# A change to a kernel

A Trainium2 kernel in raw Bass. Each change is traced through the code before it is run; then its result is given, and at the end why.

## The inputs

From the reference program:

~~~python
D_MODEL = 1024
BATCH = 1
SEQ = 512
DEPTH = 1
N_GROUPS = 4
GROUP_WIDTH = D_MODEL // N_GROUPS
HEAD_DIM = 64
GROUP_HEADS = GROUP_WIDTH // HEAD_DIM
CONV_CH = GROUP_WIDTH
CONV_WIDTH = 3
NSA_HEADS = GROUP_HEADS
CMP_LEN = 32
CMP_STRIDE = 16
SLC_LEN = 64
N_SLC = 16
WINDOW = 512
CMP_HIDDEN = GROUP_WIDTH
MLA_HEADS = GROUP_HEADS
Q_LORA = 3 * GROUP_WIDTH // 4
KV_LORA = GROUP_WIDTH // 2
NOPE_DIM = HEAD_DIM
ROPE_DIM = HEAD_DIM // 2
V_DIM = HEAD_DIM
ROPE_THETA = 10000.0
SB_HEADS = GROUP_HEADS
N_BUCKETS = 32
MAX_DISTANCE = 128
D_FF = 4 * D_MODEL
Q_BLOCK = 128
EPS = 1e-6
A_SIZES = [CONV_CH] * 3
NSA_SIZES = [NSA_HEADS * HEAD_DIM] + [HEAD_DIM] * 6 + [3 * NSA_HEADS]
MLA_SIZES = [Q_LORA, KV_LORA, ROPE_DIM]
SB_SIZES = [SB_HEADS * HEAD_DIM] * 3
IN_SIZES = A_SIZES + NSA_SIZES + MLA_SIZES + SB_SIZES
IN_COLS = sum(IN_SIZES)
f32 = jnp.float32
MEM_LEN = 256
HG_HEADS = 4
HG_KEY_DIM = 128
HG_VAL_DIM = 128
HG_KW = HG_HEADS * HG_KEY_DIM
HG_CHUNK = 64
def setup_inputs(seed=0):
    out = dict(first_inputs(seed))
    for name, value in second_inputs(seed + 1).items():
        if name != "x":
            out[name + "_2"] = value
    return out
def setup_inputs(seed=0):
    import zlib
    import numpy as np
    out = dict(_drawn_inputs(seed))
    spreads = {}
    factors = {'conv_b': 6.658,
     'nsa_q_norm': 8.0,
     'nsa_k_norm': 8.0,
     'mla_q_a_norm': 7.111,
     'mla_kv_norm': 5.164,
     'mla_q_norm': 7.855,
     'mla_k_norm': 7.165,
     'out_norm_w': 3.592,
     'norm2_w': 3.543,
     'norm_mix_2': 8.0,
     'lower_bounds_2': 8.0,
     'hg_norm_2': 8.0,
     'attn_sink_2': 8.0,
     'norm_mem_2': 8.0,
     'norm_mem_kv_2': 8.0,
     'norm_ffn_2': 20.468,
     'conv_b_2': 56.433,
     'final_norm_2': 8.039}
    for name, (base, spread) in spreads.items():
        noise = np.random.default_rng([zlib.crc32(name.encode()), seed]).standard_normal(out[name].shape)
        drawn = base * np.exp(spread * noise) if base else spread * noise
        out[name] = __import__('jax').numpy.asarray(drawn.astype(out[name].dtype))
    for name, factor in factors.items():
        out[name] = (out[name] * factor).astype(out[name].dtype)
    return out
~~~

## The kernel

This version passes the check below. Parts that the changes do not touch are left out, as marked.

~~~python
import math
from contextlib import ExitStack
import numpy as np
import concourse.bass as bass
from concourse import mybir
ALU = mybir.AluOpType
ACT = mybir.ActivationFunctionType
AX_X = mybir.AxisListType.X
F32 = mybir.dt.float32
F32R = mybir.dt.float32r
I32 = mybir.dt.int32
U32 = mybir.dt.uint32
P = 128
S = 512
D = 1024
TT = S // P
# ... lines 17 to 22 left out
PAIRS = 2
PART = 1024
N_CMP = 31
# ... lines 26 to 32 left out
def make_consts():
# ... lines 34 to 38 left out
    row, col = np.arange(P)[:, None], np.arange(P)[None, :]
# ... lines 40 to 75 left out
    at, where = 0, {}
# ... lines 77 to 93 left out
def two_blocks(nc, A, out):
    consts, where, _ = make_consts()
    ctx = ExitStack()
    with ctx:
# ... lines 98 to 101 left out
        SHARED = where["suffix"][0]
# ... lines 103 to 108 left out
        for names in (b1_names, b2_names):
            at = SHARED
# ... lines 111 to 120 left out
        col_at, at = {}, 0
# ... lines 122 to 124 left out
        def col(name, i=0, rows=slice(0, P)):
            return col_sb[rows, col_at[name] + i:col_at[name] + i + 1]
# ... lines 127 to 135 left out
        arena = sb("arena", 32 * S)
        strips = sb("strips", 4 * S)
        cmp_bias = sb("cmp_bias", 4 * S)
        sq = sb("sq", 4 * S)
# ... lines 140 to 144 left out
        prob = sb("prob", 2 * S)
        prob_t = sb("prob_t", 2 * S)
        small = sb("small", 64)
        def tile(buf, i, w=S):
            return buf[:, i * w:(i + 1) * w]
# ... lines 150 to 153 left out
        def ar(i, n=1):
            return arena[:, i * S:(i + n) * S]
        bank = [ctx.enter_context(nc.psum_tensor(f"bank{i}", [P, S], F32)) for i in range(8)]
        ident, ones, blk64 = const("ident"), const("ones"), const("blk64")
# ... lines 158 to 184 left out
        taken_dve = sem("taken_dve")
# ... lines 186 to 197 left out
        bias_out = sem("bias_out")
        bias_in = sem("bias_in")
        act_own = sem("act_own")
        dve_own = sem("dve_own")
# ... lines 202 to 205 left out
        blocks_out = sem("blocks_out")
# ... lines 207 to 228 left out
        def link(eng, who, ins):
            own[who][0] += 1
            ins.then_inc(own[who][1], 1)
            eng.wait_ge(own[who][1], own[who][0])
# ... lines 233 to 300 left out
        def part_list(i):
# ... lines 302 to 306 left out
            for cols, c0, src, *base in loads[i]:
                k, c = src.shape[1], src.shape[2]
                at = base[0] if base else 0
# ... lines 310 to 389 left out
        for kv in range(2):
# ... lines 391 to 471 left out
        for n, first in (("qr", 0), ("z", 2), ("v", 6), ("g", 8)):
            for h in range(8 if n == "z" else 4):
                split(f"{n}{h}", f"p{first + h // 2}", (h % 2) * P)
# ... lines 475 to 487 left out
        def taken(eng, name):
            n = tile_at[name]
            who = tiles[n][1]
            eng.wait_ge(taken_act if who == "act" else taken_dve, count(who, n + 1))
# ... lines 492 to 495 left out
        def filled(eng, name):
            eng.wait_ge(tile_filled, tile_at[name] + 1)
            return bank[bank_at[name]]
        def wait_released(eng, i):
            kind, value = released[i]
            eng.wait_ge({"tile": tile_filled, "split": w_split, "cmp": cmp_read}[kind], value)
# ... lines 502 to 510 left out
        def part(buf, name):
# ... lines 512 to 514 left out
            at = (pair_at[name] % PAIRS) * PART
            return buf[:, at:at + KT * cols].rearrange("p (k c) -> p k c", c=cols)
        next_part = {"act": 0, "pool": 0, "dve": w_part_at["wo0"]}
        def round_weights(eng, upto):
            while next_part["act"] <= w_part_at[upto]:
# ... lines 520 to 522 left out
                if name not in LAST_PARTS and pair_at[name] >= PAIRS:
# ... lines 524 to 526 left out
                    else:
                        filled(eng, last)
# ... lines 529 to 553 left out
                nc.gpsimd.tensor_tensor(part(w_low, name), raw_part(name), part(w_high, name).bitcast(F32),
                                        ALU.subtract).then_inc(w_split, 1)
                next_part["pool"] += 1
        AB, AV, AQ, KCVC, KSKW, KS2, KW2 = 0, 2, 4, 6, 7, 8, 9
# ... lines 558 to 568 stand in the diff
        blocks = ar(KCVC)
        misc = ar(MISC)
        hidden = misc[:, 0:128].rearrange("p (a n) -> p a n", n=32)
# ... lines 572 to 582 stand in the diff
            norms.append((src, lhs, rows, width, n, outs))
        lo, hi = slice(0, 64), slice(64, P)
        add_norm("cq", [ar(CQ), ar(CQ + 1)[lo]], [ones, ones[lo]], P, S, 192, [
            (ar(CQ), ar(CQ), col("qa"), (0, P)), (ar(CQ + 1)[lo], ar(CQ + 1)[lo], col("qa", 1, lo), (0, 64))])
# ... lines 587 to 600 stand in the diff
                if (t, h) == ("mq", 3):
                    add_out_norm(0)
# ... lines 603 to 610 stand in the diff
            add_norm(f"r{h}", [ar(h)], [ones], P, S, P, [(ar(h), ar(h), col("hgn", h), (0, P))])
        NORM_BANK = (4, 5)
        OUT_NORM_BANK = {"y1": 7, "y2": 7, "y3": 5}
        def norm_bank(name):
            return bank[OUT_NORM_BANK.get(name, NORM_BANK[norm_at[name] % 2])]
        def norm_squares(eng, name):
# ... lines 617 to 620 left out
            for i, a in enumerate(src):
                r0 = a.shape[0]
                last = nc.scalar.activation(sq[0:r0, (2 * (u % 2) + i) * S:(2 * (u % 2) + i) * S + w], a, ACT.Square)
            last.then_inc(nrm_sq, 1)
        def norm_sums(eng, name):
# ... lines 626 to 630 left out
            for i, a in enumerate(src):
                r0 = a.shape[0]
                at = (2 * (u % 2) + i) * S
                last = nc.tensor.matmul(norm_bank(name)[0:rows, 0:w], lhs[i], sq[0:r0, at:at + w],
# ... lines 635 to 654 left out
        def normed(eng, name):
            eng.wait_ge(nrm_out, norm_at[name] + 1)
        bigs, big_at, split_big_at = [], {}, {}
        def add_big(name, src, dst, gain, w=S):
# ... lines 659 to 673 left out
        def big_square(eng, name, k):
# ... lines 675 to 679 left out
            nc.scalar.activation(sq[:, (n % 2) * S:(n % 2) * S + w], src(k), ACT.Square).then_inc(big_sq, 1)
        def square_sum(eng, k):
            eng.wait_ge(big_sq, k + 1)
            nc.tensor.matmul(bank[BIG_BANK][:, :], ones, tile(sq, k % 2), start=k == 0, stop=k == 7).then_inc(big_add, 1)
# ... lines 684 to 687 left out
        def big_sum(eng, name):
            b = big_at[name]
            w = bigs[b][3]
            for k in range(8):
                n = 8 * b + k
                eng.wait_ge(big_sq, n + 1)
                s_k = sq[:, (n % 2) * S:(n % 2) * S + w]
# ... lines 695 to 731 left out
        def gained_high(eng, name, k, last_tile=None):
# ... lines 733 to 735 left out
            nc.scalar.activation(nt(k)[0], src(k), ACT.Copy, scale=col(gain, k)).then_inc(big_high, 1)
        def gained_low(eng, name, k):
# ... lines 738 to 740 left out
            nc.vector.scalar_tensor_tensor(low, src(k), col(gain, k), high.bitcast(F32), ALU.mult, ALU.subtract)\
                .then_inc(big_out, 1)
        LAST_TILES = ("wo7", "up31", "va", "mx7", "memo7", "u2_21")
        def nt_free(eng, name, k):
            if k == KT - 1:
                filled(eng, name)
# ... lines 747 to 751 left out
        def merge_at(m):
            return (ar(24), ar(25), ar(26), tile(prob, 0), tile(prob, 1), tile(prob_t, 0), tile(prob_t, 1),
                    tile(sq, 1))[m]
# ... lines 755 to 776 left out
        def round_hidden(eng, name, parts, n, before, up, ready=None, then=None):
# ... lines 778 to 792 left out
        units = []
        for hp in range(2):
            for h in (2 * hp, 2 * hp + 1):
                for qt in range(TT):
                    for kind in ("cmp", "slc", "win"):
                        units.append((kind, h, qt))
        N_NSA = len(units)
        for h in range(4):
            for qt in range(TT):
                units.append(("mla", h, qt))
        N_B1 = len(units)
        for h in range(8):
            for qt in range(TT):
                units.append(("gqa", h, qt))
        N_GQA = len(units)
        for h in range(4):
            for qt in range(TT):
                units.append(("mem", h, qt))
        N_ALL = len(units)
# ... lines 812 to 816 left out
        OUT_BANK = (5, 7)
        def score_bank(u):
            if units[u][0] == "mem":
                return bank[MEM_SCORE_BANK[u % 4]]
            return bank[(GQA_SCORE_BANK if units[u][0] == "gqa" else B1_SCORE_BANK)[u % 2]]
        def trans_bank(u):
            return bank[(GQA_TRANS_BANK if units[u][0] == "gqa" else TRANS_BANK)[u % 2]]
# ... lines 824 to 827 left out
        def key_tiles(u):
            kind, h, qt = units[u]
            if kind == "gqa":
                return list(range(max(0, qt - 1), min(TT - 1, qt + 1) + 1))
            if kind == "mem":
                return [0, 1]
            if kind == "cmp":
                return [0]
            return list(range(qt + 1))
        def width(u):
            return N_CMP if units[u][0] == "cmp" else P * len(key_tiles(u))
        def head_rows(h):
# ... lines 840 to 846 stand in the diff
                2 * h if kind == "mem" else h // 2)
        def scores(eng, u):
            kind, h, qt = units[u]
            if kind == "gqa":
                eng.wait_ge(score_sh, u - 1)
                if qt == 0 and h % 2 == 0:
                    eng.wait_ge(rope2, 2 + h // 2)
            elif kind == "mem":
                eng.wait_ge(exp_out, u - 3)
            elif u >= 2:
                eng.wait_ge(exp_out, u - 1)
# ... lines 858 to 869 stand in the diff
                k0 = key_tiles(u)[0] * P
                last = nc.tensor.matmul(b[:, 0:w], ar(QA + h // 2)[:, qs], ar(KA[2 * (h // 4) + h % 2])[:, k0:k0 + w],
                                        start=True, stop=True)
            else:
                for i in range(2):
                    last = nc.tensor.matmul(b[:, 0:w], ar(MEMQ + 2 * h + i)[:, qs], mem_k[:, 2 * h + i, :],
                                            start=i == 0, stop=i == 1)
# ... lines 877 to 884 stand in the diff
            b = score_bank(u)
            nm = nmax[:, u % 4:u % 4 + 1]
            eng.wait_ge(score_mm, u + 1)
            if u >= 4:
                eng.wait_ge(trans_mm, u - 3)
            if kind in ("cmp", "mem"):
# ... lines 891 to 893 left out
            if kind in ("slc", "win"):
                add = strips[:, h * S + (TT - 1 - qt) * P:(h + 1) * S]
            elif kind == "mla":
                add = const("causal")[:, (TT - 1 - qt) * P:S]
            else:
                k0 = (key_tiles(u)[0] - qt + 1) * P
                add = const("band")[:, k0:k0 + w]
            ins = nc.vector.tensor_tensor_reduce(prob_of(u), b[:, 0:w], add, -scale, NO_KEY, ALU.add, ALU.min, nm)
            if kind == "gqa":
# ... lines 903 to 905 left out
        def exps(eng, u):
            kind, h, qt = units[u]
            b = score_bank(u)
            nm, total = nmax[:, u % 4:u % 4 + 1], rsum[:, u % 4:u % 4 + 1]
            eng.wait_ge(score_sh, u + 1)
            if kind in ("cmp", "mem"):
                nc.scalar.activation(prob_of(u), b[:, 0:width(u)], ACT.Exp, bias=nm, scale=SCALE[kind],
                                     accum_out=total).then_inc(exp_out, 1)
                return
            if kind == "gqa":
                nc.scalar.activation(esink[:, u % 4:u % 4 + 1], sink_sb[:, h:h + 1], ACT.Exp, bias=nm)
            nc.scalar.activation(prob_of(u), prob_of(u), ACT.Exp, bias=nm, scale=-1.0,
                                 accum_out=total).then_inc(exp_out, 1)
        def normalise(eng, u):
            kind, h, qt = units[u]
            total, inv = rsum[:, u % 4:u % 4 + 1], rinv[:, u % 4:u % 4 + 1]
            eng.wait_ge(exp_out, u + 1)
            if kind == "cmp":
                link(eng, "dve", nc.vector.tensor_scalar(total, total, 1e-30, None, ALU.max))
            if kind == "gqa":
                link(eng, "dve", nc.vector.tensor_tensor(total, total, esink[:, u % 4:u % 4 + 1], ALU.add))
            link(eng, "dve", nc.vector.reciprocal(inv, total))
            if kind in ("cmp", "slc", "win"):
                g = 12 * qt + 3 * h + ("cmp", "slc", "win").index(kind)
                ins = nc.vector.tensor_scalar(prob_of(u), prob_of(u), inv, gates[:, g:g + 1], ALU.mult, ALU.mult)
            else:
                ins = nc.vector.tensor_scalar(prob_of(u), prob_of(u), inv, None, ALU.mult)
            ins.then_inc(prob_out, 1)
        def turn(eng, u):
            eng.wait_ge(prob_out, u + 1)
# ... lines 936 to 945 stand in the diff
        def copy_turned(eng, u):
# ... lines 947 to 955 stand in the diff
                nc.scalar.activation(dst, src, ACT.Copy).then_inc(trans_act, 1)
        def values(eng, u):
            kind, h, qt = units[u]
            copied(eng, u)
            g = out_group(u)
            if kind == "mem":
                if qt == 0:
                    eng.wait_ge(head_out, g)
                for m in range(2):
                    for i in range(2):
                        last = nc.tensor.matmul(
                            bank[OUT_BANK[m]][:, qt * P:(qt + 1) * P], mem_v[:, i, (2 * h + m) * P:(2 * h + m + 1) * P],
                            prob_t[:, (u % 2) * S + i * P:(u % 2) * S + (i + 1) * P], start=i == 0, stop=i == 1)
                last.then_inc(pv_mm, 1)
# ... lines 970 to 992 stand in the diff
            eng.wait_ge(pv_mm, u + 1)
            g = out_group(u)
            if units[u][0] == "mem":
                for m in range(2):
                    nc.scalar.activation(dst[m], bank[OUT_BANK[m]][:, :], ACT.Copy).then_inc(head_out, 1)
            else:
                nc.scalar.activation(dst, bank[OUT_BANK[g % 2]][:, :], ACT.Copy).then_inc(head_out, 1)
        def attend_pe(eng, u0, u1, ahead_by=3, between=None):
# ... lines 1001 to 1011 left out
        def attend_act(eng, u0, u1, pair_end, between=None):
# ... lines 1013 to 1025 left out
        def attend_dve_early(eng, u0, u1, between=None):
# ... lines 1027 to 1038 left out
        def attend_dve(eng, u0, u1, between=None):
# ... lines 1040 to 1051 left out
        def pair_end_b1(eng, u):
            kind, h, qt = units[u]
            if kind in ("win", "mla") and h % 2 == 1 and qt == TT - 1:
                take_heads(eng, u, yt(2 + h // 2 if kind == "win" else 4 + h // 2))
        ST_W = [S - kt * P for kt in range(TT)]
        ST_AT = [0, 512, 896, 1152]
        def stick(h, kt, which):
            at = (SZ * S) + (h % 2) * 2560 + which * 1280 + ST_AT[kt]
            return arena[:, at:at + ST_W[kt]]
        def stick_scores(eng, h, between=None):
            for kt in range(TT):
# ... lines 1063 to 1065 left out
                r = head_rows(h)
# ... lines 1067 to 1070 left out
        def stick_sums(eng, h, between):
            eng.wait_ge(sb_sp, 4 * h + 4)
            for kt in range(TT):
# ... lines 1074 to 1077 left out
                last = nc.tensor.matmul(b[:, 0:ST_W[kt]], const("suffix"), stick(h, kt, 1), start=True,
                                        stop=kt == TT - 1)
                for later in range(kt + 1, TT):
                    last = nc.tensor.matmul(b[:, (later - kt) * P:ST_W[kt]], ones, stick(h, later, 1), start=False,
                                            stop=later == TT - 1)
                last.then_inc(sb_c, 1)
                between(eng, kt)
        def stick_values(eng, h):
            for kt in range(TT):
                eng.wait_ge(sb_e, 4 * h + kt + 1)
                last = nc.tensor.matmul(bank[OUT_BANK[h // 2]][head_rows(h), kt * P:S],
                                        sv[:, kt, 64 * h:64 * h + 64], stick(h, kt, 0),
                                        start=kt == 0, stop=kt == TT - 1)
            last.then_inc(sb_o, 1)
        def stick_logs(eng, h):
            for kt in range(TT):
# ... lines 1094 to 1122 left out
        def take_stick(eng, hp):
            eng.wait_ge(sb_o, 2 * hp + 2)
            nc.scalar.activation(yt(6 + hp), bank[OUT_BANK[hp]][:, :], ACT.Copy).then_inc(head_out, 1)
        QH, FG, VR, GR, QA = 0, 4, 12, 16, 20
# ... lines 1127 to 1129 left out
        va_flat = ar(29, 3)[:, 0:5 * 64 * TT]
# ... lines 1131 to 1176 left out
        G_KEY = (ar(27), tile(cmp_bias, 3))
        G_SUM = (ar(28), acc[:, :])
        G_X = (ar(29), ar(30), tile(sq, 0), tile(sq, 2))
        N_X = len(G_X)
# ... lines 1181 to 1187 left out
        LEVELS = 7
# ... lines 1189 to 1234 left out
        def rec_end_mul(eng, g):
            eng.wait_ge(end_exp, g + 1)
            q, h = G_QUERY[g % 2], g // 2
            at = P - 1 if g % 2 == 0 else 0
# ... lines 1239 to 1306 left out
        def level_scores(eng, g, i):
            at = 8 * g + i
# ... lines 1309 to 1312 left out
            if at >= 2:
                eng.wait_ge(level_out, at - 1)
            for c in range(TT):
                cs = slice(c * P, (c + 1) * P)
                keys, qs = (G_X[(LEVELS * g + i - 1) % N_X],) * 2 if i else (G_KEY[g % 2], ar(QH + g // 2))
                last = nc.tensor.matmul(bank[at % 2][:, cs], keys[:, cs], qs[:, cs], start=True, stop=True)
            last.then_inc(level_mm, 1)
        def level_keep(eng, g, i):
            at = 8 * g + i
            eng.wait_ge(level_mm, at + 1)
            dst = G_SCORE[g % 2].rearrange("p (c t) -> p c t", t=P)
            src = bank[at % 2][:, :].rearrange("p (c t) -> p c t", t=P)
            if i == 0:
                if g >= 2:
                    eng.wait_ge(rec_mm, g // 2)
                ins = nc.vector.tensor_tensor(dst, src, ident.unsqueeze(1).to_broadcast([P, TT, P]), ALU.mult)
            else:
                eng.wait_ge(level_out, at)
                mask = const(f"lv{'fb'[g % 2]}{i - 1}").bitcast(U32).unsqueeze(1).to_broadcast([P, TT, P])
                ins = nc.vector.copy_predicated(dst, mask, src)
            ins.then_inc(level_out, 1)
        def rec_values(eng, h):
# ... lines 1335 to 1338 left out
            for c in range(TT):
                cs = slice(c * P, (c + 1) * P)
                terms = [(ar(VR + c)[:, h * P:(h + 1) * P], G_SCORE[d][:, cs]) for d in range(2)]
                for d in range(2):
                    i = c - 1 if d == 0 else TT - 2 - c
# ... lines 1344 to 1365 left out
        def mem_raw_pair(i):
            return ar((CQ, CQ + 1, CKV, KSKW)[i])
        def mem_raw(k):
            return mem_raw_pair(k // 2)[:, 256 * (k % 2):256 * (k % 2 + 1)]
        def mem_square(k):
            return ar(SQT, 4)[:, 256 * k:256 * (k + 1)]
        x_tok = ar(16, 8).rearrange("p (t d) -> p t d", d=D)
# ... lines 1373 to 1380 stand in the diff
            r = col_at[name] + i
            n, w = src.shape
            column_loads.append((row_stage[r % P:r % P + n, r // P, c0:c0 + w], src))
        def vector(name, v, i=0, c0=0):
# ... lines 1385 to 1391 left out
        for c0 in (0, 64):
            vector("qn", A["nsa_q_norm"][0], 0, c0)
            vector("kn0", A["nsa_k_norm"][0, 0], 0, c0)
            vector("kn12", A["nsa_k_norm"][0, 1 + c0 // 64], 0, c0)
        for kv in range(2):
            rows_of("pos", A["cmp_pos"][0, kv].rearrange("(j a) d -> j (a d)", a=2), 16 * kv)
# ... lines 1398 to 1439 left out
                    for dst, src in column_loads:
                        eng.dma_start(dst, src).then_inc(cols_in, 16)
                fetch(i)
            eng.wait_ge(out_done, 16 * 4)
# ... lines 1444 to 1450 stand in the diff
            eng.dma_start(const_sb[:, SHARED:SHARED + b1_cols],
                          A["consts"][:, SHARED:SHARED + b1_cols]).then_inc(const1_in, 16)
            for h in range(4):
                taken(eng, f"fwd{h}1")
                if h:
                    eng.wait_ge(bias_out, 32 * h)
                eng.dma_start(strip_dram[h].rearrange("(p y) -> p y", y=STRIP), stage_strip).then_inc(bias_out, 16)
                eng.dma_start(fwd_dram[h].rearrange("(p y) -> p y", y=FWD), stage_fwd).then_inc(bias_out, 16)
                split_weights(eng, ("kcvc", "n_q0", "n_q1", "a_c0")[h])
            eng.wait_ge(bias_out, 128)
            for h in range(4):
                eng.dma_start(
                    strips[:, h * S:(h + 1) * S],
# ... lines 1464 to 1470 stand in the diff
            for k in range(8):
                eng.wait_ge(mem_sq, k // 2 + 1)
                a = acc[:, 0:256]
# ... lines 1474 to 1496 left out
            nc.gpsimd.memset(small[:, 62:63], 0.0).then_inc(gqa_zero, 1)
# ... lines 1498 to 1515 left out
        def _(eng):
            eng.wait_ge(const_in, 16)
            def turn_input(k):
                eng.wait_ge(x_in[k // 4], 16)
                b = open_tile(eng, f"x{k}")
                for t in range(TT):
                    last = nc.tensor.transpose(b[:, t * P:(t + 1) * P], x_tok[:, t, k * P:(k + 1) * P], ident)
# ... lines 1523 to 1528 left out
            nc.tensor.transpose(bank[7][0:P, 0:KT], row_stage[0:KT, 0, :], ident[0:KT, 0:KT]).then_inc(cols_turned, 1)
# ... lines 1530 to 1557 left out
            def turn_tokens(eng, name, from_tile, src):
                taken(eng, from_tile)
                b = open_tile(eng, name)
                for t in range(TT):
                    last = nc.tensor.transpose(b[:, t * P:(t + 1) * P], src[:, t * P:(t + 1) * P], ident)
# ... lines 1563 to 1641 left out
            def features_and_compress(name, kv, half):
                if half == 0:
                    open_tile(eng, f"hid{kv}")
                    eng.wait_ge(blocks_out, kv + 1)
# ... lines 1646 to 1725 left out
            b = open_tile(eng, "kc")
# ... lines 1727 to 1736 left out
            b = open_tile(eng, "vc")
# ... lines 1738 to 1747 left out
            def mem_pair(eng, u):
# ... lines 1749 to 1758 left out
                for k in (k0, k0 + 1):
                    if is_key:
                        at = k * 256 + (u // 4 % 2) * P
# ... lines 1762 to 1836 left out
            def att_branch(m, k):
# ... lines 1838 to 1840 left out
                at = 256 * k + (m % 2) * P
# ... lines 1842 to 1862 left out
            for m in range(8):
# ... lines 1864 to 1867 left out
                for k in range(4):
                    at = 512 * k + (m % 4) * P
# ... lines 1870 to 1899 left out
        def _(eng):
            nc.scalar.preload_act_table_set("natural_log_exp_and_others")
            def take(name, dst, rows=P, w=S, func=ACT.Copy, scale=1.0, bias=0.0):
                b = filled(eng, name)
                nc.scalar.activation(dst, b[0:rows, 0:w], func, scale=scale, bias=bias).then_inc(taken_act, 1)
# ... lines 1905 to 2124 left out
            def pair_end_gqa(eng, u):
                _, h, qt = units[u]
# ... lines 2127 to 2171 left out
            def pair_end_mem(eng, u):
                _, h, qt = units[u]
# ... lines 2174 to 2204 left out
        def _(eng):
# ... lines 2206 to 2209 left out
            def take(name, dst, rows=P, w=S):
                b = filled(eng, name)
                nc.vector.tensor_copy(dst, b[0:rows, 0:w]).then_inc(taken_dve, 1)
            for k in range(4):
                take(f"x{k}", xt(k))
# ... lines 2215 to 2219 left out
            for k in range(4, 8):
                take(f"x{k}", xt(k))
# ... lines 2222 to 2231 left out
            def take_normed(name, dst, rows=P):
                b = filled(eng, name)
                nc.vector.tensor_tensor(dst, b[0:rows, :], in_rb[0:rows, :], ALU.mult).then_inc(taken_dve, 1)
            def take_query(name, dst):
                b = filled(eng, name)
                nc.vector.scalar_tensor_tensor(dst, b[:, :], 0.125, in_rb[:, :], ALU.mult, ALU.mult).then_inc(taken_dve, 1)
            def take_raw_pairs():
                b = filled(eng, "kcvc")
# ... lines 2240 to 2242 left out
                last.then_inc(taken_dve, 1)
            def take_bias(h, kind):
                if h:
                    eng.wait_ge(bias_out, 32 * h)
                dst, rows, w = {"strip": (stage_strip, P, STRIP // 2), "fwd": (stage_fwd, N_CMP, FWD // 2)}[kind]
                for i in range(2):
                    take(f"{kind}{h}{i}", dst[:, i * w:(i + 1) * w], rows, w)
            def rope(r, src, dsts, rows):
                eng.wait_ge(turned, r + 1)
                t1, t2 = rope_scratch[rows, 0:S], rope_scratch[rows, S:2 * S]
# ... lines 2253 to 2259 left out
            def gated_conv(i):
                b = filled(eng, f"a_u{i}")
                taken(eng, f"a_c{i}")
                v, y = ar(AB + i), tile(sq, 1 + 2 * i)
                nc.vector.tensor_tensor(v, v, b[:, :], ALU.mult).then_inc(taken_dve, 1)
                taken(eng, f"a_u{i}")
                link(eng, "dve", nc.vector.tensor_tensor(v, v, in_rb[:, :], ALU.mult))
                link(eng, "dve", nc.vector.tensor_scalar(y, v, col("conv_w", 4 + i), col("conv_b", i),
                                                         ALU.mult, ALU.add))
                link(eng, "dve", nc.vector.scalar_tensor_tensor(y[:, 1:S], v[:, 0:S - 1], col("conv_w", 2 + i),
                                                                y[:, 1:S], ALU.mult, ALU.add))
                link(eng, "dve", nc.vector.scalar_tensor_tensor(y[:, 2:S], v[:, 0:S - 2], col("conv_w", i),
                                                                y[:, 2:S], ALU.mult, ALU.add))
                nc.vector.tensor_tensor(y, y, in_rb[:, :], ALU.mult).then_inc(conv_v, 1)
            def conv_gate(i):
                b = filled(eng, f"a_b{i}")
                eng.wait_ge(conv_v, 2)
                nc.vector.tensor_tensor(yt(i), tile(sq, 1 + 2 * i), b[:, :], ALU.mult).then_inc(taken_dve, 1)
            def blocks_of(kv):
                src = (kcd, vcd)[kv].rearrange("p (n l) -> p l n", l=16)
                dst = (blocks, ar(AV + 1))[kv][:, 0:16 * N_CMP].rearrange("p (j n) -> p j n", n=N_CMP)
                pos = col_sb[:, col_at["pos"] + 16 * kv:col_at["pos"] + 16 * kv + 16].unsqueeze(2)
                for half in range(2):
                    js = slice(8 * half, 8 * half + 8)
                    last = nc.vector.tensor_tensor(dst[:, js, :], src[:, 0:16:2, half:half + N_CMP],
                                                   pos[:, js, :].to_broadcast([P, 8, N_CMP]), ALU.add)
                last.then_inc(blocks_out, 1)
            def hidden_silu(kv):
                b = filled(eng, f"hid{kv}")
                eng.wait_ge(hid_exp, kv + 1)
                e = hid_e[:, :, 0:N_CMP]
                link(eng, "dve", nc.vector.tensor_scalar(e, e, 1.0, None, ALU.add))
                link(eng, "dve", nc.vector.reciprocal(e, e))
                nc.vector.tensor_tensor(hidden[:, 2 * kv:2 * kv + 2, 0:N_CMP],
                                        b[:, 0:64].rearrange("p (a n) -> p a n", n=32)[:, :, 0:N_CMP], e,
                                        ALU.mult).then_inc(taken_dve, 1)
                taken(eng, f"hid{kv}")
                nc.vector.tensor_copy(small[:, 60:61], e[:, 0, 0:1]).then_inc(hid_out, 1)
# ... lines 2298 to 2308 left out
            nc.vector.reciprocal(gates, gates).then_inc(gates_out, 1)
            norm_apply(eng, "cq")
            take_normed("nv", ar(MK))
            take_bias(1, "fwd")
# ... lines 2313 to 2322 stand in the diff
            take_bias(3, "strip")
# ... lines 2324 to 2335 stand in the diff
            query_rope(1)
            norm_apply(eng, "mk0")
            query_rope(2)
            norm_apply(eng, "mk1")
# ... lines 2340 to 2350 left out
            take_query("s_q1", ar(SQT + 1))
            norm_apply(eng, "mq2")
            take_normed("s_k0", ar(SKT))
            hidden_silu(1)
# ... lines 2355 to 2362 stand in the diff
                    take_normed(f"s_v{u // 4 - 1}", sv_raw[u // 4 - 1])
                if u - 1 in STICK_TURN_AT:
                    i = STICK_TURN_AT.index(u - 1)
                    b = filled(eng, f"svt{i}")
                    nc.vector.tensor_copy(sv[:, :, i * P:(i + 1) * P], b[:, :].rearrange("p (t c) -> p t c", c=P))\
                        .then_inc(taken_dve, 1)
                if u not in range(8, 12):
                    return
                for k in (2 * u - 16, 2 * u - 15):
                    nc.vector.scalar_tensor_tensor(mem_t(k), mem_raw(k), col("nmkv", k), mem_rb, ALU.mult, ALU.mult)\
# ... lines 2373 to 2375 left out
            for h in range(4):
# ... lines 2377 to 2379 left out
                take(f"memv{h}", mem_v1[h])
# ... lines 2381 to 2393 left out
            def add_to_residual(name, k):
                b = filled(eng, name)
                nc.vector.tensor_tensor(xt(k), xt(k), b[:, :], ALU.add).then_inc(taken_dve, 1)
# ... lines 2397 to 2445 left out
            def relu_of(m):
                b = filled(eng, f"up{m}")
# ... lines 2448 to 2450 left out
                dve.scalar_tensor_tensor(ar(m), b[:, :], 0.0, rb[:, 0:S], ALU.max, ALU.mult).then_inc(taken_dve, 1)
# ... lines 2452 to 2479 left out
            for i in range(5):
                name, dst = (f"qa{i}", ar(QA + i)) if i < 4 else ("ka", ar(K_RAW))
                b = filled(eng, name)
                nc.vector.tensor_tensor(dst, b[:, :], rb[:, 0:S], ALU.mult).then_inc(taken_dve, 1)
# ... lines 2484 to 2492 left out
            def silu_of(h, name, dst, exp_done):
# ... lines 2494 to 2496 left out
                dve.scalar_tensor_tensor(q, b[:, :], P ** -0.5 if name == "qr" else 1.0, q, ALU.mult, ALU.mult)\
                    .then_inc(taken_dve, 1)
            b = filled(eng, "va")
            nc.vector.tensor_tensor(tile(strips, 2), b[:, :], rb[:, 0:S], ALU.mult).then_inc(taken_dve, 1)
            eng.wait_ge(trig_act, 2)
            split_on_dve(eng, w_part_at["qr1"])
            def rope_of(i):
# ... lines 2504 to 2511 left out
                lo, hi = slice(0, 64), slice(64, P)
# ... lines 2513 to 2517 left out
            for i in range(4):
                rope_of(i)
                silu_of(i, "qr", QH, qr_exp)
                if i == 0:
                    b = filled(eng, "vat")
                    nc.vector.tensor_copy(va[:, :, 1:4:2, :], b[:, :].rearrange("p (t a c) -> p t a c", a=2, c=64))\
                        .then_inc(taken_dve, 1)
                split_on_dve(eng, w_part_at["qr2"] + i)
            def rest_of_tile(eng, u):
# ... lines 2527 to 2535 left out
                elif name:
# ... lines 2537 to 2539 left out
                    dve.tensor_copy(dst, b[:, :].rearrange("p (t d) -> p t d", d=P)).then_inc(taken_dve, 1)
# ... lines 2541 to 2544 left out
            def att_gate(m):
                b = filled(eng, f"att{m}")
                eng.wait_ge(gate_sig, 2 * m + 1)
                dve.tensor_tensor(merge_at(m), b[:, :], merge_at(m), ALU.mult).then_inc(taken_dve, 1)
# ... lines 2549 to 2575 left out
            for m in range(8):
                b = filled(eng, f"rec{m}")
                eng.wait_ge(gate_sig, 16)
                dve.tensor_tensor(gate_at(m), b[:, :], gate_at(m), ALU.mult).then_inc(taken_dve, 1)
# ... lines 2580 to 2585 left out
            for m in range(8):
                b = filled(eng, f"memq{m}")
                eng.wait_ge(big_rb, big_at["mem"] + 1)
                dve.tensor_tensor(ar(MEMQ + m), b[:, :], rb[:, 0:S], ALU.mult).then_inc(taken_dve, 1)
                low_ahead(eng, f"memq{m}")
            def rests_of_head(eng, u):
                _, h, qt = units[u]
# ... lines 2593 to 2603 left out
            def conv2(m):
# ... lines 2605 to 2609 left out
                dve.tensor_tensor(g[:, 1:S + 1], b[:, :], rb[:, 0:S], ALU.mult).then_inc(taken_dve, 1)
# ... lines 2611 to 2615 left out
            for i in range(11):
# ... lines 2617 to 2619 left out
                for m in (2 * i, 2 * i + 1):
# ... lines 2621 to 2627 left out
                    dve.tensor_tensor(ar(m), x, b[:, :], ALU.mult).then_inc(taken_dve, 1)
# ... lines 2629 to 2658 left out
~~~

## The check

Each version is built for the chip and then run in the instruction-level simulator with its race detector on. The run must end, and the outputs must be finite and agree with the reference within bounds. A version can fail by a data race, a semaphore race, a deadlock, NaN or inf, wrong values, a read of memory that it has not written, or a refusal by the build. The simulator fills memory that was never written with NaN and refuses most reads of bytes that still belong to an earlier tile.

## Change 1, to the kernel above

~~~diff
--- before.py
+++ after.py
@@ -558,11 +558,14 @@
         SZ = 10
         CQ, MQ, MK = 10, 12, 16
         SQT, SKT, CKV = 20, 22, 24
-        NV, SV, MV = 25, 26, 28
+        NV, SV = 25, 2
         KCD, MISC = 30, 31
-        nv = ar(NV)
+        nv_raw = ar(KCD)
+        nv_flat = arena[:, NV * S:NV * S + 5 * 64 * TT]
+        nv = nv_flat.rearrange("p (t a c) -> p t a c", a=5, c=64)
+        mv_flat = arena[:, NV * S + 5 * 64 * TT:NV * S + 11 * 64 * TT]
+        mv = mv_flat.rearrange("p (n a c) -> p n a c", a=3, c=64)
         sv = ar(SV, 2).rearrange("p (t c) -> p t c", c=256)
-        mv = ar(MV, 2).rearrange("p (t c) -> p t c", c=256)
         gates = small[:, 0:48]
         kcd = ar(KCD)
         vcd = ar(AV)
@@ -572,11 +575,13 @@
         hid_e = misc[:, 128:192].rearrange("p (a n) -> p a n", n=32)
         kc_raw = misc[:, 192:224]
         kc = misc[:, 224:256]
-        vc = misc[:, 256:320]
+        vc = misc[:, 320:512]
         yt = (ar(AB), ar(AB + 1), ar(AQ), ar(AQ + 1), ar(KS2), ar(KW2), ar(SQT), ar(SQT + 1)).__getitem__
-        nmax = misc[:, 320:324]
-        rsum = misc[:, 324:328]
-        rinv = misc[:, 328:332]
+        nmax = misc[:, 256:260]
+        rsum = misc[:, 260:264]
+        rinv = misc[:, 264:268]
+        def query(h):
+            return tile(cmp_bias, h)
         norms, norm_at = [], {}
         def add_norm(name, src, lhs, rows, width, n, outs):
             norm_at[name] = len(norms)
@@ -587,14 +592,14 @@
         add_norm("ckv", [ar(CKV)], [ones], P, S, P, [(ar(CKV), ar(CKV), col("kvn"), (0, P))])
         add_norm("kskw", [ar(KSKW)], [blk64], P, S, 64, [
             (ar(KS2)[lo], ar(KSKW)[lo], col("kn12", 0, lo), (0, 64)),
-            (ar(KS2)[hi], ar(KSKW)[lo], col("kn12", 0, lo), (0, 64)),
-            (ar(KW2)[lo], ar(KSKW)[hi], col("kn12", 0, hi), (64, P)),
-            (ar(KW2)[hi], ar(KSKW)[hi], col("kn12", 0, hi), (64, P))])
+            (ar(KW2)[lo], ar(KSKW)[hi], col("kn12", 0, hi), (64, P))])
         def add_out_norm(g):
             add_norm(f"y{g}", [yt(2 * g), yt(2 * g + 1)], [ones, ones], P, S, 256,
                      [(yt(2 * g + i), yt(2 * g + i), col("onw", 2 * g + i), (0, P)) for i in range(2)])
         for i in range(2):
-            add_norm(f"q{i}", [ar(AQ + i)], [blk64], P, S, 64, [(ar(AQ + i), ar(AQ + i), col("qn"), (0, P))])
+            add_norm(f"q{i}", [ar(AQ + i)], [blk64], P, S, 64, [
+                (query(2 * i)[lo], ar(AQ + i)[lo], col("qn", 0, lo), (0, 64)),
+                (query(2 * i + 1)[lo], ar(AQ + i)[hi], col("qn", 0, hi), (64, P))])
         r96 = slice(0, 96)
         for t, base, gain in (("mk", MK, "mkn"), ("mq", MQ, "mqn")):
             for h in range(4):
@@ -603,8 +608,7 @@
                 add_norm(f"{t}{h}", [ar(base + h)[r96]], [ones[r96, r96]], 96, S, 96,
                          [(ar(base + h)[r96], ar(base + h)[r96], col(gain, 0, r96), (0, 96))])
         add_norm("kc", [kc_raw[lo, 0:N_CMP]], [ones[lo, 0:64]], 64, N_CMP, 64, [
-            (kc[lo, 0:N_CMP], kc_raw[lo, 0:N_CMP], col("kn0", 0, lo), (0, 64)),
-            (kc[hi, 0:N_CMP], kc_raw[lo, 0:N_CMP], col("kn0", 0, lo), (0, 64))])
+            (kc[lo, 0:N_CMP], kc_raw[lo, 0:N_CMP], col("kn0", 0, lo), (0, 64))])
         for g in range(1, 4):
             add_out_norm(g)
         for h in range(4):
@@ -840,7 +844,7 @@
             return slice(64 * (h % 2), 64 * (h % 2) + 64)
         def pv_last(u):
             kind, h, qt = units[u]
-            return h % 2 == 1 and qt == TT - 1 if kind == "gqa" else kind not in ("cmp", "slc")
+            return kind not in ("cmp", "slc") and h % 2 == 1 and qt == TT - 1
         def out_group(u):
             kind, h, qt = units[u]
             return {"cmp": 0, "slc": 0, "win": 0, "mla": 2, "gqa": 6, "mem": 10}[kind] + (
@@ -858,12 +862,8 @@
             b = score_bank(u)
             w, qs = width(u), slice(qt * P, (qt + 1) * P)
             if kind in ("cmp", "slc", "win"):
-                r = head_rows(h)
-                keys = {"cmp": kc, "slc": ar(KS2), "win": ar(KW2)}[kind][r, 0:w]
-                last = nc.tensor.matmul(b[:, 0:w], ar(AQ + h // 2)[r, qs], keys, start=True, stop=kind != "cmp")
-                if kind == "cmp":
-                    last = nc.tensor.matmul(b[:, 0:w], cmp_bias[0:N_CMP, h * S + qt * P:h * S + (qt + 1) * P],
-                                            ident[0:N_CMP, 0:N_CMP], start=False, stop=True)
+                keys = {"cmp": kc, "slc": ar(KS2), "win": ar(KW2)}[kind][:, 0:w]
+                last = nc.tensor.matmul(b[:, 0:w], query(h)[:, qs], keys, start=True, stop=True)
             elif kind == "mla":
                 last = nc.tensor.matmul(b[:, 0:w], ar(MQ + h)[0:96, qs], ar(MK + h)[0:96, 0:w], start=True, stop=True)
             elif kind == "gqa":
@@ -877,8 +877,10 @@
             last.then_inc(score_mm, 1)
         SCALE = {"cmp": 64 ** -0.5, "slc": 64 ** -0.5, "win": 64 ** -0.5, "mla": 96 ** -0.5, "gqa": 64 ** -0.5,
                  "mem": 256 ** -0.5}
+        def prob_buffer(u):
+            return (tile(prob, 0), tile(prob, 1), tile(sq, 2), tile(sq, 3))[u % 4]
         def prob_of(u):
-            return (tile(prob, 0), tile(prob, 1), tile(sq, 2), tile(sq, 3))[u % 4][:, 0:width(u)]
+            return prob_buffer(u)[:, 0:width(u)]
         def shift(eng, u):
             kind, h, qt = units[u]
             scale, w = SCALE[kind], width(u)
@@ -936,10 +938,9 @@
             if u >= 2:
                 copied(eng, u - 2)
             b = trans_bank(u)
-            p = prob_of(u)
+            p = prob_buffer(u)
             for i in range(len(key_tiles(u))):
-                w = min(P, width(u))
-                last = nc.tensor.transpose(b[0:w, i * P:(i + 1) * P], p[:, i * P:i * P + w], ident)
+                last = nc.tensor.transpose(b[:, i * P:(i + 1) * P], p[:, i * P:(i + 1) * P], ident)
             last.then_inc(trans_mm, 1)
         def copied(eng, u):
             eng.wait_ge(trans_dve if u % 2 else trans_act, u // 2 + 1)
@@ -947,9 +948,8 @@
             eng.wait_ge(trans_mm, u + 1)
             if u >= 2:
                 eng.wait_ge(pv_mm, u - 1)
-            r = N_CMP if units[u][0] == "cmp" else P
             w = P * len(key_tiles(u))
-            dst, src = prob_t[0:r, (u % 2) * S:(u % 2) * S + w], trans_bank(u)[0:r, 0:w]
+            dst, src = prob_t[:, (u % 2) * S:(u % 2) * S + w], trans_bank(u)[:, 0:w]
             if u % 2:
                 nc.vector.tensor_copy(dst, src).then_inc(trans_dve, 1)
             else:
@@ -970,23 +970,20 @@
                 return
             if qt == 0 and h % 2 == 0 and kind in ("cmp", "mla", "gqa") and g >= 2:
                 eng.wait_ge(head_out, g - 1)
-            o = bank[OUT_BANK[g % 2]][head_rows(h), qt * P:(qt + 1) * P]
-            if kind == "gqa":
-                o = bank[OUT_BANK[g % 2]][:, qt * P:(qt + 1) * P]
+            o = bank[OUT_BANK[g % 2]][:, qt * P:(qt + 1) * P]
+            odd = h % 2
+            first = qt == 0 and not odd and kind not in ("slc", "win")
             n = len(key_tiles(u))
             for i, kt in enumerate(key_tiles(u)):
-                r = N_CMP if kind == "cmp" else P
                 if kind == "cmp":
-                    v = vc[0:N_CMP, 0:64]
+                    v, at = vc, 64 * (1 - odd)
                 elif kind in ("slc", "win"):
-                    v = nv[:, kt * P + (64 if kind == "win" else 0):kt * P + (64 if kind == "win" else 0) + 64]
+                    v, at = nv_flat, 320 * kt + (P if kind == "win" else 0) + 64 * (1 - odd)
                 elif kind == "mla":
-                    v = mv[:, kt, 64 * h:64 * h + 64]
+                    v, at = mv_flat, 192 * (2 * kt + h // 2) + 64 * odd
                 else:
-                    at = 320 * kt + P * (h // 4) + 64 * (1 - h % 2)
-                    v = va_flat[:, at:at + P]
-                first = qt == 0 and h % 2 == 0 if kind == "gqa" else kind not in ("slc", "win")
-                last = nc.tensor.matmul(o, v, prob_t[0:r, (u % 2) * S + i * P:(u % 2) * S + (i + 1) * P],
+                    v, at = va_flat, 320 * kt + P * (h // 4) + 64 * (1 - odd)
+                last = nc.tensor.matmul(o, v[:, at:at + P], prob_t[:, (u % 2) * S + i * P:(u % 2) * S + (i + 1) * P],
                                         start=i == 0 and first, stop=i == n - 1 and pv_last(u))
             last.then_inc(pv_mm, 1)
         def take_heads(eng, u, dst):
@@ -1373,8 +1370,8 @@
         hot_sb = ar(26, 4)[0:33, 0:STRIP + FWD]
         rel_rep = ar(31)[0:33].rearrange("b (h p) -> b h p", p=P)
         stage_strip, stage_fwd = prob_t[:, 0:STRIP], prob[0:N_CMP, 0:FWD]
-        rope_scratch = ar(SV, 2)
-        sv_raw = ar(AV), ar(KCD)
+        rope_scratch = prob
+        sv_raw = ar(KCVC), tile(sq, 0)
         row_stage = ar(24)[:, 0:2 * P].rearrange("r (g p) -> r g p", p=P)
         column_loads = []
         def rows_of(name, src, i=0, c0=0):
@@ -1444,7 +1441,10 @@
         @block.gpsimd
         def _(eng):
             eng.dma_start(const_sb[:, 0:SHARED], A["consts"][:, 0:SHARED]).then_inc(const_in, 16)
-            nc.gpsimd.memset(small[:, 60:62], 0.0)
+            link(eng, "pool", nc.gpsimd.memset(small[:, 60:62], 0.0))
+            link(eng, "pool", nc.gpsimd.memset(ar(KS2, 2)[64:P], 0.0))
+            link(eng, "pool", nc.gpsimd.memset(prob[64:P, :], 0.0))
+            link(eng, "pool", nc.gpsimd.memset(cmp_bias[64:P, :], 0.0))
             eng.wait_ge(x_in[1], 16)
             eng.dma_start(hot_sb, A["hot"]).then_inc(hot_in, 16)
             split_weights(eng, "ckv")
@@ -1464,7 +1464,7 @@
                     strip_dram[h, P - 1:P - 1 + P * (STRIP - 1)].rearrange("(p y) -> p y", y=STRIP - 1)[:, 0:S],
                 ).then_inc(bias_in, 16)
                 eng.dma_start(
-                    cmp_bias[0:N_CMP, h * S:(h + 1) * S],
+                    query(h)[64:64 + N_CMP],
                     fwd_dram[h, 480:480 + N_CMP * (FWD - 16)].rearrange("(p y) -> p y", y=FWD - 16)[:, 0:S],
                 ).then_inc(bias_in, 16)
             split_weights(eng, "a_u1")
@@ -2313,10 +2313,11 @@
             norm_apply(eng, "ckv")
             take_raw_pairs()
             take_bias(2, "strip")
-            take("nvt", nv)
             taken(eng, "kcvc")
-            for kv in range(2):
-                blocks_of(kv)
+            blocks_of(0)
+            eng.wait_ge(blocks_out, 1)
+            take("nvt", nv_raw)
+            blocks_of(1)
             take_normed("kskw", ar(KSKW))
             take_bias(2, "fwd")
             take_normed("n_q0", ar(AQ))
@@ -2324,12 +2325,21 @@
             norm_apply(eng, "kskw")
             take_normed("n_q1", ar(AQ + 1))
             take_bias(3, "fwd")
+            nc.vector.memset(nv[:, :, 0:5:2, :], 0.0)
+            nc.vector.memset(vc, 0.0)
+            nc.vector.tensor_copy(kc[64:P, 0:N_CMP], ident[64:P, 64:64 + N_CMP])
+            taken(eng, "nvt")
+            link(eng, "dve", nc.vector.tensor_copy(nv[:, :, 1:4:2, :], nv_raw.rearrange("p (t a c) -> p t a c", a=2, c=64)))
+            nc.vector.memset(mv[:, :, 1, :], 0.0)
             eng.wait_ge(const1_in, 16)
             rope(0, ar(CQ + 1), [ar(MK + h) for h in range(4)], slice(64, 96))
             norm_apply(eng, "q0")
             take_normed("a_c0", ar(AB))
             for i in range(2):
-                take(f"mv{i}", ar(MV + i))
+                b = filled(eng, f"mv{i}")
+                nc.vector.tensor_copy(mv[:, 4 * i:4 * i + 4, 0:3:2, :], b[:, :].rearrange("p (n a c) -> p n a c", a=2, c=64))\
+                    .then_inc(taken_dve, 1)
+            eng.wait_ge(bias_out, 128)
             query_rope(0)
             norm_apply(eng, "q1")
             take_normed("a_c1", ar(AB + 1))
@@ -2355,8 +2365,11 @@
             norm_apply(eng, "y0")
             norm_apply(eng, "mq3")
             norm_apply(eng, "kc")
+            normed(eng, "kc")
+            for u in range(4):
+                nc.vector.memset(prob_buffer(u)[:, N_CMP:P], 0.0)
             take_normed("s_k1", ar(SKT + 1))
-            take("vc", vc[0:N_CMP], N_CMP, 64)
+            take("vc", vc[0:N_CMP, 64:P], N_CMP, 64)
             eng.wait_ge(mem_factor, 1)
             def normalise_memory(eng, u):
                 if u in (4, 8):
~~~

### Trace

1. Hunks in order.
   - Arena map: NV keeps tile 25 but is now 1280 columns. mv is 1536 columns right after it. SV moves to tile 2. `nv_raw` is tile 30.
   - misc: vc moves to 320:512, nmax/rsum/rinv to 256:268. `query(h)` is a tile of cmp_bias.
   - Norms: kskw, q0/q1 and kc get new outputs.
   - `pv_last`, scores, `prob_buffer`, turn, `copy_turned` and values all work on 128 partitions.
   - `rope_scratch` becomes prob. `sv_raw` becomes tile 6 and sq tile 0.
   - Pool: three zero memsets and links. The bias DMA targets partitions 64:95.
   - DVE: nvt is reordered, memsets and copies are added, there is a wait on `bias_out`, and the vc take moves.

2. Does the new arena layout collide? nv spans 25·512 to +1280 (tiles 25 to 27.5). mv runs from there to +2816 (tile 30.5), so it covers columns 0:256 of KCD, which is also nv_raw. On DVE, `blocks_of(0)` reads kcd, then `eng.wait_ge(blocks_out, 1)`, then `take("nvt", nv_raw)`. Later `taken(eng, "nvt")`, and the copy out of nv_raw sits in `link`, which waits for its completion. Only afterwards come `memset(mv[:, :, 1, :])` and the mv copies. Every reuse of tile 30 here has a wait.

3. hot_sb is `ar(26, 4)[0:33]` and rel_rep is tile 31. Can the nv, vc and kc writes land while PE still needs them? They follow `take_bias(3, "fwd")`, whose `filled` waits for the last bias tile; strip 3 was taken before. TensorE matmuls complete in program order, per the Trainium skill's TensorE page, so the bias matmuls are done.

4. sv at tiles 2 and 3 overlays vcd and the kv=1 blocks in `ar(AV + 1)`. The printed sv copies stand in the unit loop, after `hidden_silu(1)`, which waits `filled hid1`. The PE reads of those blocks are complete by then. sv_raw[0] is tile 6, holding kv=0 blocks, whose hid0 matmuls precede hid1. sv_raw[1] is sq tile 0, last squared for kc (index 14, even, tile 0), and `normed(eng, "kc")` comes first. No overlap is left in the printed lines.

5. rope_scratch on prob overlaps stage_fwd, which is prob partitions 0:31. `rope(0, ..., slice(64, 96))` uses other partitions. Query ropes come after `eng.wait_ge(bias_out, 128)`: four heads of two DMAs at 16 each give 128, so all stage reads have landed. Could that wait hang? Pool issues head 3's DMAs after `taken fwd31`, which DVE has already taken, and after `split_weights` up to n_q1, whose tile DVE already took. The two DMAs stand before `split_weights("a_c0")`. No cycle forms.

6. Pool memsets of KS2/KW2, prob and cmp_bias at 64:P. Each is in `link`, so Pool waits for completion, and later Pool increments such as w_split and the DMA completions carry the order to PE and DVE. The bias DMA into `query(h)[64:64 + N_CMP]` is issued by the same Pool block after `bias_out` 128. DVE writes only partitions 0:64 of query, so the two writers are disjoint. `own["pool"]` is set up in left-out lines.

7. Scores by hand. For cmp, query rows 0:64 are q, 64:95 the bias, 95:128 zero. kc rows 0:64 are normalised keys; rows 64:128 are `ident[64:P, 64:64 + N_CMP]`, so row 64+j has its one at column j. The product is q·k plus bias, as the removed second matmul gave. For slc/win, KS2 and KW2 rows 64:128 are zero, so the bias rows add zero. Query 2i+1 takes `ar(AQ + i)[hi]` to lo with factor range (64, P), the same form that KW2[lo] has, and qn is loaded at c0 0 and 64. All 128 rows have a writer.

8. Does the full transpose of a cmp unit read unwritten columns? `prob_buffer(u)[:, N_CMP:P]` is zeroed for all four buffers. Unit 0 (cmp) uses buffer 0, unit 3 (cmp) buffer 3, unit 6 buffer 2, unit 9 buffer 1. Later cmp units find finite old probabilities in columns 31:128; they become prob_t rows 31:128, which meet zero vc rows. sq tile 2 was last squared for mq3 (index 13), whose apply precedes. sq tile 3 held conv output, read earlier by DVE. Finite and harmless.

9. Value windows.
   - vc data at 64:128: an even head reads 64:192 (data, zero), an odd head 0:128 (zero, data).
   - nv slots per kt are 0, slc, 0, win, 0: slc even at 64, odd at 0; win even at 192, odd at 128.
   - mv slots are head, 0, head: h=3, kt=3 gives n=7, at 1344+64=1408, ending at 1536, the exact end.
   - vc's largest window ends at 192, its exact width.
   - nv's last is 960+192+128=1280.

   The split of mv{i} into n 4i..4i+3 matches 2·kt + pair.

10. PSUM accumulation. For NSA group 0, only cmp, h=0, qt=0, i=0 has `first`. The PSUM page of the Trainium skill says this clears the bits of the whole bank over the written quadrants. Output now covers all 128 partitions, so qt=1..3 overwrite on clear bits, then slc, win and the odd head add. Group 1 (h=2, bank 7) starts again with cmp. mla h=0 starts group 2 after `head_out >= 1`. Stop comes on win/mla, odd head, qt 3. The odd head adds zeros into rows 0:64 and its data into 64:128, so `take_heads` reads complete pairs.

11. Are unlinked DVE writes visible to PE? The memsets of nv, vc and the kc tail precede the linked nv copy and later DVE increments (score_sh, nrm_out) that PE reaches through the unit chain. The Trainium skill gives VectorE as strict FIFO, so a later completion covers them. The mv writes carry `taken_dve`. Operands: Pool touches only SBUF, and DVE copies have at most one PSUM input.

12. Destinations such as mem_t and mem_v1, and early uses of cmp_bias or tiles 8 and 9, are in left-out lines; the verdict does not rest on them.

13. Weighing: the riskiest new access is mv over the half of tile 30 that still held nv_raw, closed by the `link` on the nv copy; next is the widened cmp transpose, closed by the four buffer memsets and zero vc rows. No fault follows from the printed lines, so a pass is forecast, with some doubt left for the unseen buffer users.

Verdict before the run: it passes the check (chance of passing: 77 in 100).

### Result

The version passed the check. It also gave the right result on a Trainium2 chip.

## Why change 1 passed

A near version failed with a data race:

~~~text
RaceCondition: Single-core race (core 0)
READ(arena) without proper synchronization with prior op WRITE(arena) which is DVE instruction #67, but this READ is only synchronized with DVE instructions through #60.
Prior Instruction I-11944 : DVE Memset out=[dt.float32@arena_set+14144:[[16384, 128], [192, 8], [1, 64]]] mode=Const constant=0 
Current Instruction I-11948 : DVE TensorCopy wait:S[taken_dve]>=24 out=[dt.float32@arena_set+12864:[[16384, 128], [320, 4], [128, 2], [1, 64]]] in=[dt.float32@arena_set+15360:[[16384, 128], [1, 512]]]  update:S[dve_own]++1
~~~

From that version to this one:

~~~diff
--- before.py
+++ after.py
@@ -2327,9 +2327,9 @@
             take_bias(3, "fwd")
             nc.vector.memset(nv[:, :, 0:5:2, :], 0.0)
-            nc.vector.memset(mv[:, :, 1, :], 0.0)
             nc.vector.memset(vc, 0.0)
             nc.vector.tensor_copy(kc[64:P, 0:N_CMP], ident[64:P, 64:64 + N_CMP])
             taken(eng, "nvt")
             link(eng, "dve", nc.vector.tensor_copy(nv[:, :, 1:4:2, :], nv_raw.rearrange("p (t a c) -> p t a c", a=2, c=64)))
+            nc.vector.memset(mv[:, :, 1, :], 0.0)
             eng.wait_ge(const1_in, 16)
             rope(0, ar(CQ + 1), [ar(MK + h) for h in range(4)], slice(64, 96))
~~~

The tightest place is arena tile 30. `nv_raw = ar(KCD)` covers columns 15360:15872. `mv_flat` starts at 25·512+1280 = 14080 and is 1536 wide, so it ends at 15616 and shares 256 columns with `nv_raw`.

`mv[:, :, 1, :]` starts at 14144 with step 192. Its eighth run is 15488:15552, which is columns 128:192 of `nv_raw`. The near version issued that memset before the copy out of `nv_raw`.

The message names this pair: I-11944, the Memset at `arena_set+14144`, and I-11948, the TensorCopy from `arena_set+15360`, on one engine. By the message the copy was synchronized with DVE only through #60, and the memset is #67. The zeros would also have replaced the selection values of key tile 1 (`t=1, a=0`); that loss of values was not run.

Here `taken(eng, "nvt")` orders the fill before the copy. `link(eng, "dve", ...)` makes DVE wait for the copy, and only then comes `nc.vector.memset(mv[:, :, 1, :], 0.0)`. The rule is that a DVE read of bytes that an earlier DVE instruction wrote needs a semaphore wait or an explicit drain between the two. It comes from the message, and the Trainium skill's Vector engine page names the semaphore for a read after a write.

The trace in hindsight. The forecast was right. Step 2 decided it: it found that `mv` covers columns 0:256 of tile 30, that the nv copy sits in `link`, and that "Only afterwards come" the memset and the mv copies. Recounted, mv ends at 15616 and tile 30 starts at 15360, so 256 columns is correct. One sentence of step 11 is too wide: only the two mv copies carry `taken_dve`, while `nc.vector.memset(mv[:, :, 1, :], 0.0)` carries no increment and rests, like the other memsets, on a later DVE increment.

Steps 5, 6 and 12 leaned on left-out lines, namely the waits inside `split_weights`, the setup of `own["pool"]` and the buffers of `mem_t` and `mem_v1`. The simulator pass settles that no race or hang came from these in the run, and the chip run gave the right result.

To carry over. When a packed, strided buffer is laid partly over a staging tile, compute the last run of every memset in columns, and check that the last read of the staging tile is waited for before that memset issues, even when both run on VectorE.
